# A change to a kernel

A Trainium2 kernel in raw Bass. Each change is traced through the code before it is run; then its result is given, and at the end why.

## The inputs

From the reference program:

~~~python
D_MODEL = 1024
BATCH = 1
SEQ = 256
DEPTH = 2
N_MIXERS = 4
GROUP_WIDTH = D_MODEL // N_MIXERS
HEADS = 4
HEAD_DIM = GROUP_WIDTH // HEADS
CONV_WIDTH = 3
SGU_CHUNK = 128
GLA_KEY_DIM = HEAD_DIM // 2
GLA_GATE_RANK = 16
GLA_GATE_NORMALIZER = 16.0
LA_CHUNK = 16
D_FF = 2816
N_EXPERTS = 8
TOP_K = 2
D_FF_EXPERT = 3584
N_MOD = 6
N_DENSE_LAYERS = (DEPTH + 1) // 2
N_MOE_LAYERS = DEPTH // 2
EPS = 1e-6
PROJ_SIZES = (
    GROUP_WIDTH, GROUP_WIDTH, GROUP_WIDTH,
    GROUP_WIDTH, GROUP_WIDTH,
    HEADS * GLA_KEY_DIM, HEADS * GLA_KEY_DIM, GROUP_WIDTH,
    GLA_GATE_RANK, GROUP_WIDTH,
    GROUP_WIDTH, GROUP_WIDTH, GROUP_WIDTH, GROUP_WIDTH,
)
IN_PROJ_WIDTH = sum(PROJ_SIZES)
N_HEADS = 16
HEAD_DIM_2 = D_MODEL // N_HEADS
HD = N_HEADS * HEAD_DIM_2
ROT_DIM = HEAD_DIM_2 // 4
ROPE_THETA = 500000.0
Q_BLOCK = 128
N_KV_GROUPS = 2
HEADS_PER_GROUP = N_HEADS // N_KV_GROUPS
CMP_LEN = 32
CMP_STRIDE = 16
CMP_HIDDEN = 256
SLC_LEN = 64
SLC_TOPK = 16
WIN = 512
def setup_inputs(seed=0):
    out = dict(first_inputs(seed))
    for name, value in second_inputs(seed + 1).items():
        if name != "x":
            out[name + "_2"] = value
    return out
def setup_inputs(seed=0):
    import zlib
    import numpy as np
    out = dict(_drawn_inputs(seed))
    spreads = {}
    factors = {'norm_ffn_g': 3.015,
     'sgu_norm_g': 8.0,
     'sgu_b': 8.0,
     'gla_b_gate': 5.515,
     'gla_norm_g': 7.513,
     'hgrn_lower_bounds': 3.35,
     'hgrn_norm_g': 8.0,
     'a_norm_2': 4.768,
     'a_b_f_2': 2.891,
     'a_q_gain_2': 8.0,
     'a_k_gain_2': 7.142,
     'kv_norm_2': 8.0,
     'kc_pe_2': 22.148,
     'vc_pe_2': 63.003,
     'kc_gain_2': 8.0,
     'ks_gain_2': 8.0,
     'kw_gain_2': 8.0,
     'b_norm_2': 8.0,
     'b_b_gate_2': 46.884,
     'b_q_gain_2': 8.0,
     'f_norm_2': 2.698,
     'f_conv_b_2': 5.654}
    for name, (base, spread) in spreads.items():
        noise = np.random.default_rng([zlib.crc32(name.encode()), seed]).standard_normal(out[name].shape)
        drawn = base * np.exp(spread * noise) if base else spread * noise
        out[name] = jnp.asarray(drawn.astype(out[name].dtype))
    for name, factor in factors.items():
        out[name] = (out[name] * factor).astype(out[name].dtype)
    return out
~~~

## The kernel

This version passes the check below. Parts that the changes do not touch are left out, as marked.

~~~python
from contextlib import ExitStack
import numpy as np
import concourse.bass as bass
from concourse import mybir
F32 = mybir.dt.float32
I32 = mybir.dt.int32
ALU = mybir.AluOpType
ACT = mybir.ActivationFunctionType
AX = mybir.AxisListType.X
P = 128
T = 256
NT = T // P
D = 1024
KD = D // P
# ... lines 15 to 17 left out
SETW = 3072
NSLOT = 7
# ... lines 20 to 22 left out
N_EXP = 8
# ... lines 24 to 27 left out
NH = 16
AUG = HD + 2
GRP = 2
# ... lines 31 to 39 left out
def _columns():
    at, out = 0, {}
# ... lines 42 to 52 left out
def _rows():
    at, out = 0, {}
    for name, n in [("og", 2 * 512), ("qk_g", 2 * HD), ("kc_g", HD), ("ks_g", HD), ("kw_g", HD),
                    ("bq_g", HD), ("b_bg", 48), ("inv", 8)]:
        out[name] = (at, n)
        at += n
    return out, at
ROW, NROW = _rows()
ADA_SETS = 2 * KD
IN_SETS = 8
# ... lines 63 to 68 stand in the diff
CMP_SETS = 3
BQ_SETS = 3
# ... lines 71 to 77 stand in the diff
def head_at(h):
    return (0, h, 32) if h < 4 else (1 + (h - 4) // 2, (h - 4) % 2, HD)
class Track:
    def __init__(self, eng, sems, own):
        self.e, self.sems, self.own = eng, sems, own
        self.made, self.seen = {}, {}
        self.units = 0
        self.full = 0
    def wait(self, event, n=1):
        self.seen[event] = self.seen.get(event, 0) + n
        self.e.wait_ge(self.sems(event), self.seen[event])
    def count_on(self, ins, event):
        self.made[event] = self.made.get(event, 0) + 1
        ins.then_inc(self.sems(event), 1)
    def done(self, ins, event=None):
        event = event or self.own
        self.count_on(ins, event)
        self.e.wait_ge(self.sems(event), self.made[event])
def program(nc, ins, out, upto=99):
    ctx = ExitStack()
    with ctx:
        def sb(name, shape, dt=F32):
            return ctx.enter_context(nc.sbuf_tensor(name, shape, dt))
        sem_of = {}
        def sems(name):
            if name not in sem_of:
                sem_of[name] = ctx.enter_context(nc.semaphore(name))
            return sem_of[name]
        ring = sb("ring", [P, NSLOT, SETW])
        x = sb("x", [P, NT, D])
        h_t = sb("h_t", [P, 2 * NH * AUG])[:, :]
        ym_t = sb("ym_t", [P, 2 * NH * AUG])[:, :]
        h_aug, y_aug = h_t, ym_t
        h_t = h_t[:, 0:KD * T].rearrange("p (k t) -> p k t", k=KD)
        ym_t = ym_t[:, 0:KD * T].rearrange("p (k t) -> p k t", k=KD)
        yacc_b = sb("yacc", [P, NT * D])[:, :]
        yacc = yacc_b.rearrange("p (a d) -> p a d", a=NT)
        proj = sb("proj", [P, 6144])[:, :]
        gate = sb("gate", [P, 2, D])
        scr = sb("scr", [P, 9400])[:, :]
# ... lines 118 to 121 left out
        ident = sb("ident", [P, P])
        cneg = sb("cneg", [P, P])
# ... lines 124 to 136 left out
        def stat(n, dt=F32):
            at_st[0] += n
            v = st[:, at_st[0] - n:at_st[0]]
            return v if dt == F32 else v.bitcast(dt)
        ssq, ms, rt, rstd = (stat(64) for _ in range(4))
        csil = stat(KD)
        amod = [stat(KD) for _ in range(2)]
        bmod = [stat(KD) for _ in range(2)]
        lb, oml = stat(2), stat(2)
        lbt = stat(8)
        comb = stat(NT * N_EXP).rearrange("p (a e) -> p a e", a=NT)
        lg = stat(NT * N_EXP)
        top8 = stat(NT * 8)
        idx8 = stat(NT * 8, mybir.dt.uint32)
        idxf = stat(NT * 8)
        gap2 = stat(NT * 2)
        nmx = stat(12).rearrange("p (b n) -> p b n", b=3)
        sms = stat(12).rearrange("p (b n) -> p b n", b=3)
        rgs = stat(12).rearrange("p (b n) -> p b n", b=3)
        bnst, mv = stat(12), stat(4)
# ... lines 157 to 162 stand in the diff
        pf = proj[:, 0:FMB * T].rearrange("p (b t) -> p b t", b=FMB)
        pt = proj[:, FMB * T:FMB * T + NT * TMW].rearrange("p (a n) -> p a n", a=NT)
        adac = proj[:, 0:SETW]
        o8 = proj[:, 0:1024].rearrange("p (a n) -> p a n", a=NT)
        vm = proj[:, 1024:2048].rearrange("p (a n) -> p a n", a=2)
        QBDN = 3 * NCH * P
        qbd = scr[:, 0:QBDN + P]
# ... lines 170 to 175 left out
        zc = yacc_b[:, 0:512].rearrange("p (b t) -> p b t", b=2)
        oc = yacc_b[:, 512:1024].rearrange("p (b t) -> p b t", b=2)
        gl = yacc_b[0:16, 1600:1856]
        sgb = proj[:, 0:1024].rearrange("p (j t) -> p j t", j=4)
# ... lines 180 to 185 stand in the diff
        o_tok = yacc
        pb = [qkv[:, 0, i * 512:(i + 1) * 512] for i in range(3)]
        ptb = [qkv[:, 1, i * 512:(i + 1) * 512] for i in range(3)]
        kvt = scr[:, 4096:5120].rearrange("p (a n) -> p a n", a=NT)
        kk_t = scr[0:HD, 5120:6144].rearrange("p (b g t) -> p b g t", b=2, g=GRP)
        xr = scr[:, 6144:7168].rearrange("p (b g t) -> p b g t", b=2, g=GRP)
        hid, hid2 = (scr[:, 7168 + 120 * i:7288 + 120 * i] for i in range(2))
# ... lines 193 to 203 left out
        bank = [ctx.enter_context(nc.psum_tensor(f"bank{i}", [P, 512], F32)) for i in range(8)]
        def slot(n):
            return ring[:, n % NSLOT, :]
        def landed(e, n, it=0, k=0):
            v = 16 * (n // NSLOT + 1)
            e.wait_ge(sems(f"landed{n % NSLOT}"), v + it if k else v)
        block = ctx.enter_context(nc.Block())
        at = {}
# ... lines 212 to 223 left out
        def _(sp):
# ... lines 225 to 227 left out
            for j in range(NSLOT):
                sp.dma_start(ring[:, j, :], w[j]).then_inc(sems(f"landed{j}"), 16)
            turns = last // NSLOT - 1
            with sp.Fori(0, turns) as i:
                for j in range(NSLOT):
                    sp.wait_ge(sems(f"free{j}"), i + 1)
                    sp.dma_start(ring[:, j, :], w[bass.ds((i + 1) * NSLOT + j, 1)].rearrange("a p n -> (a p) n")
                                 ).then_inc(sems(f"landed{j}"), 16)
            for j in range(last - NSLOT * (turns + 1)):
                sp.wait_ge(sems(f"free{j}"), turns + 1)
                sp.dma_start(ring[:, j, :], w[NSLOT * (turns + 1) + j]).then_inc(sems(f"landed{j}"), 16)
# ... lines 239 to 242 left out
        def _(pool):
# ... lines 244 to 268 left out
            for e in range(N_EXP):
                g.done(pool.memset(iota8[:, e:e + 1], float(e)))
            g.done(pool.memset(ones1, 1.0))
            g.done(pool.memset(sct[:, :, :], 0.0))
            g.count_on(pool.memset(qbd, 0.0), "consts")
            for l in range(DEPTH if upto >= 3 else 1):
# ... lines 275 to 280 stand in the diff
            mm = nc.tensor.matmul
            def take():
                if g.units >= 4:
                    pe.wait_ge(sems("evacuated"), g.units - 3)
                g.units += 1
                return bank[(g.units - 1) % 4]
            def filled(ins):
                ins.then_inc(sems("filled"), 1)
            def release(ins, n):
                ins.then_inc(sems(f"free{n % NSLOT}"), 1)
            def all_out():
                pe.wait_ge(sems("evacuated"), g.units)
            def to_features(src, tiles=KD):
                for u in range(tiles // 2):
                    b = take()
                    for k in range(2):
                        for t in range(NT):
# ... lines 298 to 306 stand in the diff
                    pe.wait_ge(sems(f"free{n % NSLOT}"), n // NSLOT + 1)
                    b = take()
                    for j in range(2 * KD):
                        last = mm(b[:, j:j + 1], adac[:, j * P:(j + 1) * P], ones[:, 0:1], start=True, stop=True)
                    filled(last)
                    for hh in range(2):
                        b = take()
# ... lines 314 to 326 left out
            def mixers(l):
# ... lines 328 to 371 left out
                for t in range(NT):
                    for blk in range(3):
                        b = take()
                        hs, kd = heads(blk)
# ... lines 376 to 427 left out
            def ffn_group(n0, s0, g0, nsteps, dn, ds_, dg):
                def hidden(j):
                    n = n0 + j
                    pe.wait_ge(sems(f"landed{n % NSLOT}"), 16 * (n // NSLOT + 1) + 16 * dn)
                    if not (isinstance(ds_, int) and s0 + j + ds_ < 3):
                        pe.wait_ge(sems("act_ready"), s0 + j - 2 + ds_)
                    b = bank[j % 4]
                    w = slot(n)[:, 0:2 * KD * P].rearrange("p (u k f) -> p u k f", u=2, k=KD)
                    for u in range(2):
                        for k in range(KD):
                            last = mm(b[:, u * T:(u + 1) * T], w[:, u, k, :], h_t[:, k, :],
                                      start=(k == 0), stop=(k == KD - 1))
                    last.then_inc(sems("hidden_full"), 1)
                def output(j):
                    n = n0 + j
                    pe.wait_ge(sems("act_ready"), s0 + j + 1 + ds_)
                    if j == 0 and not (isinstance(dg, int) and g0 + dg == 0):
                        pe.wait_ge(sems("y_out"), 4 * (g0 + dg))
                    for t in range(NT):
                        for hh in range(2):
                            last = mm(bank[4 + 2 * t + hh][:, :], actb[:, j % 4, t * P:(t + 1) * P],
                                      slot(n)[:, 2 * KD * P + hh * 512:2 * KD * P + (hh + 1) * 512],
                                      start=(j == 0), stop=(j == nsteps - 1))
                    release(last, n)
                for j in range(nsteps):
                    hidden(j)
                    if j:
                        output(j - 1)
                output(nsteps - 1)
            def ffn(n0, s0, g0):
# ... lines 458 to 461 left out
                k = NSLOT * DENSE_GROUPS
                ffn_group(n0 + k, s0 + k, g0 + DENSE_GROUPS, DENSE_SETS - k, 0, 0, 0)
            def moe(n0):
                all_out()
                for t in range(NT):
                    b = take()
                    for k in range(KD):
# ... lines 469 to 478 stand in the diff
                        scores(i)
                    if 1 <= i <= units:
                        turn(i - 1)
                    if i >= 2:
                        values(i - 2)
            def forgetting():
# ... lines 485 to 512 left out
                def scores(i):
# ... lines 514 to 517 left out
                    L = P * (t + 1)
# ... lines 519 to 544 left out
            def shared_kv():
# ... lines 546 to 562 left out
                for which in range(2):
                    for m in range(2):
                        b = take()
                        for part in range(2):
                            for i in range(16):
# ... lines 568 to 571 left out
                                wt = slot(n)[:, (tile % 12) * 256 + m * P:(tile % 12) * 256 + (m + 1) * P]
# ... lines 573 to 605 left out
            def sparse():
# ... lines 607 to 628 left out
                def scores(i):
                    t, h = i // NH, i % NH
                    gg = h // (NH // GRP)
                    L = P * (t + 1)
# ... lines 633 to 636 left out
                    for kind in range(2):
                        if t:
                            mm(b[:, kind * T:kind * T + t * P], qh, kk_t[:, kind, gg, 0:t * P], start=True, stop=True)
                        dg = slice(kind * T + t * P, kind * T + L)
# ... lines 641 to 675 left out
            for l in range(DEPTH):
                if upto < (3 if l else 1):
                    break
                ada(l)
                norm_t()
                mixers(l)
# ... lines 682 to 688 stand in the diff
                    moe(at["ffn", 1])
            if upto >= 5:
                norm_t()
                forgetting()
                out_product(at["aout"])
                norm_t()
# ... lines 695 to 706 left out
        def _(dve):
            g = Track(dve, sems, "dve_step")
            v = nc.vector
            def full():
                g.full += 1
                g.units += 1
                dve.wait_ge(sems("filled"), g.full)
                return bank[(g.units - 1) % 4]
            def full_by_set(n):
                g.units += 1
                dve.wait_ge(sems(f"free{n % NSLOT}"), n // NSLOT + 1)
                return bank[(g.units - 1) % 4]
            def out_of(ins):
                g.done(ins, "evacuated")
            def rstd_of(p, n, scale):
                g.done(v.tensor_scalar(ms[0:p, 0:n], ssq[0:p, 0:n], scale, EPS, ALU.mult, ALU.add), "ms_ready")
                g.wait("rt_ready")
                g.done(v.reciprocal(rstd[0:p, 0:n], rt[0:p, 0:n]))
# ... lines 725 to 734 stand in the diff
                    for k in range(2):
                        f = 2 * u + k
                        src = bk[:, k * T:(k + 1) * T]
                        if b is None:
                            i = v.tensor_scalar(h_t[:, f, :], src, a[:, f:f + 1], None, ALU.mult)
                        else:
                            i = v.tensor_scalar(h_t[:, f, :], src, a[:, f:f + 1], b[:, f:f + 1], ALU.mult, ALU.add)
                        if k:
                            out_of(i)
                        else:
                            g.done(i)
# ... lines 746 to 749 left out
            def ada(l):
                for half in range(2):
                    for k in range(KD):
# ... lines 753 to 760 left out
                        i.then_inc(sems(f"free{n % NSLOT}"), 1)
                        dve.wait_ge(sems(f"free{n % NSLOT}"), n // NSLOT + 1)
                    bk = full()
# ... lines 764 to 774 left out
            def mixers(l):
                for s in range(IN_SETS):
                    n = at["in", l] + s
                    for blk in range(3):
                        fb = 3 * s + blk
                        if fb < FMB:
                            bk = full_by_set(n) if blk == 2 else full()
                            out_of(v.tensor_copy(pf[:, fb, :], bk[:, 0:T]))
                    if 3 * s + 2 >= FMB:
                        w, lo = (P, 0) if s == 4 else (COLS, P + (s - 5) * COLS)
                        for t in range(NT):
                            bk = full_by_set(n) if t == NT - 1 else full()
# ... lines 787 to 811 left out
                bk = full()
# ... lines 813 to 849 left out
                for t in range(NT):
                    for blk in range(3):
                        hs, kd = heads(blk)
# ... lines 853 to 862 left out
                        bk = bank[g.units % 4]
# ... lines 864 to 900 left out
            def out_product(n0, gated):
                n = n0 + OUT_SETS - 1
                dve.wait_ge(sems(f"free{n % NSLOT}"), n // NSLOT + 1)
                for t in range(NT):
                    for hh in range(2):
                        hs = slice(hh * 512, (hh + 1) * 512)
                        src = bank[4 + 2 * t + hh][:, :]
                        if gated:
                            g.done(v.tensor_tensor(yacc[:, t, hs], src, gate[:, 0, hs], ALU.mult))
                            src = yacc[:, t, hs]
                        g.done(v.tensor_tensor(x[:, t, hs], x[:, t, hs], src, ALU.add),
                               "x_ready" if t == NT - 1 and hh == 1 else None)
            def ffn_group(n0, s0, g0, nsteps, dn, ds_, dg, conv=None, cf=None):
                turn = 0 if isinstance(ds_, int) else dg
                for j in range(nsteps):
                    n = n0 + j
                    if conv is not None:
                        dve.wait_ge(sems("pre_g"), conv + j + 1 + ds_)
                        bk = bank[j % 4]
                        for tap in (1, 0):
                            d = 2 - tap
                            if tap == 0:
                                dve.wait_ge(sems("tap1"), 2 * (conv + j + 1 + ds_))
                            for u, buf in ((0, cgb), (1, cvb)):
                                wk = cols[:, bass.ds(cf(tap, u, j), 1)]
                                v.scalar_tensor_tensor(
                                    out=buf[:, j % 4, d:T], in0=bk[:, u * T:(u + 1) * T - d], scalar=wk,
                                    in1=buf[:, j % 4, d:T], op0=ALU.mult, op1=ALU.add
                                ).then_inc(sems("tap1" if tap else ("cg_ready", "cv_ready")[u]), 1)
                        dve.wait_ge(sems("cv_ready"), conv + j + 1 + ds_)
                    dve.wait_ge(sems("sg_ready"), s0 + j + 1 + ds_)
                    if not (isinstance(ds_, int) and s0 + j + ds_ < 3):
                        m = n - 3
                        dve.wait_ge(sems(f"free{m % NSLOT}"), m // NSLOT + 1 + turn)
                    second = bank[j % 4][:, T:2 * T] if conv is None else cvb[:, j % 4, :]
                    v.tensor_tensor(actb[:, j % 4, :], second, sgb[:, j % 4, :], ALU.mult
# ... lines 937 to 954 stand in the diff
                if gated:
                    for t in range(NT):
                        g.done(v.tensor_tensor(yacc[:, t, :], yacc[:, t, :], gate[:, 1, :], ALU.mult))
                g.done(v.tensor_tensor(x[:, :, :], x[:, :, :], yacc, ALU.add), last_event)
            def ffn(n0, s0, g0, conv=None, l=0, gated=False, last_event="x_ready"):
                g.done(v.memset(yacc_b, 0.0))
                def cf(tap, u, j, i=0):
# ... lines 962 to 972 left out
            def moe(n0):
# ... lines 974 to 976 left out
                for t in range(NT):
                    ts_ = slice(t * N_EXP, (t + 1) * N_EXP)
                    g.done(v.max(top8[:, ts_], lg[:, ts_]))
                    g.done(v.max_index(idx8[:, ts_], top8[:, ts_], lg[:, ts_]))
                g.done(v.tensor_copy(idxf, idx8))
                for t in range(NT):
                    g.done(v.tensor_tensor(gap2[:, t:t + 1], top8[:, 8 * t + 1:8 * t + 2], top8[:, 8 * t:8 * t + 1],
                                           ALU.subtract), "gap_ready" if t else None)
                g.wait("expgap_ready")
# ... lines 986 to 1003 stand in the diff
                g.done(v.tensor_tensor(dst, dst, gain[0:p, :].unsqueeze(1).to_broadcast([p, heads_, HD]), ALU.mult))
            def forgetting():
                for s in range(IN_SETS):
                    n = at["ain"] + s
                    for t in range(NT):
                        bk = full_by_set(n) if t == NT - 1 else full()
# ... lines 1010 to 1016 left out
                bk = full()
# ... lines 1018 to 1030 left out
                for t in range(NT):
                    for which, dst in ((0, hv), (1, yv)):
                        src = qkv[:, t, which * D:(which + 1) * D].rearrange("p (h v) -> p h v", v=HD)
# ... lines 1034 to 1040 left out
                for i in range(NT * NH + 2):
# ... lines 1042 to 1046 left out
                    if 1 <= i <= NT * NH:
                        k = i - 1
                        L = P * (k // NH + 1)
# ... lines 1050 to 1085 left out
            def shared_kv():
                n = at["kv"]
                for which in range(2):
                    bk = full()
                    src = bk[0:HD, :].rearrange("p (g t) -> p g t", g=GRP)
                    g.done(v.tensor_copy(xr[0:HD, which, :, :], src))
                    out_of(v.tensor_copy(xr[HD:P, which, :, 0:T - 1], src[:, :, 1:T]))
                for t in range(NT):
                    bk = full_by_set(n) if t else full()
                    out_of(v.tensor_copy(kvt[:, t, 0:P], bk[:, 0:P]))
                for t in range(NT):
                    bk = full_by_set(n + 1) if t else full()
                    out_of(v.tensor_copy(kvt[:, t, P:P + COLS], bk[:, 0:COLS]))
                for which in range(2):
                    for m in range(2):
                        if which == 1 and m == 1:
                            bk = full_by_set(at["cmp"] + CMP_SETS - 1)
# ... lines 1103 to 1140 left out
            def sparse():
                for s in range(BQ_SETS):
                    n = at["bq"] + s
                    w = COLS if s < 2 else 256
                    for t in range(NT):
                        bk = full_by_set(n) if t else full()
# ... lines 1147 to 1165 left out
                for i in range(NT * NH + 2):
                    if i < NT * NH:
# ... lines 1168 to 1170 left out
                        L = P * (t + 1)
# ... lines 1172 to 1177 left out
                    if 1 <= i <= NT * NH:
                        k = i - 1
                        L = P * (k // NH + 1)
# ... lines 1181 to 1183 left out
                    if i >= 2:
# ... lines 1185 to 1190 left out
                        bk = full()
# ... lines 1192 to 1224 left out
            for l in range(DEPTH):
# ... lines 1226 to 1228 left out
                    g.wait("csil_ready")
                ada(l)
                norm(amod[0], bmod[0])
                mixers(l)
# ... lines 1233 to 1239 stand in the diff
                    moe(at["ffn", 1])
            if upto >= 4:
                norm_stats()
                dve.wait_ge(sems("ld_final"), 16)
                for t in range(NT):
                    g.done(v.tensor_scalar(x[:, t, :], x[:, t, :], rstd[:, t:t + 1], None, ALU.mult))
# ... lines 1246 to 1257 left out
                g.done(v.tensor_copy(pev, ones1), "x_ready")
# ... lines 1259 to 1267 left out
        def _(act):
# ... lines 1269 to 1273 left out
            def norm(wait=True):
                if wait:
                    g.wait("x_ready")
                for t in range(NT):
                    g.done(a(yacc[:, t, :], x[:, t, :], ACT.Square, accum_out=ssq[:, t:t + 1]),
                           "ssq_ready" if t == NT - 1 else None)
                root(P, NT)
            def mixers(l):
# ... lines 1282 to 1291 left out
                g.done(a(ks, bmid, ACT.Exp, scale=-1.0), "exp_ready")
                g.wait("bl_ready")
                g.done(a(la, la, ACT.Exp))
                g.done(a(dec, bsum.rearrange("p b (c i) -> p b c i", i=CH)[:, :, :, CH - 1], ACT.Exp))
# ... lines 1296 to 1308 stand in the diff
                                  bias=cols[:, bass.ds(cb(u, j), 1)], scale=cols[:, bass.ds(cf(2, u, j), 1)])
# ... lines 1310 to 1316 stand in the diff
                def cb(u, j, i=0):
                    return COL["f_cb"][0] + l * 44 + 22 * u + j + i
                ffn_group(s0, NSLOT, 0, conv, cf, cb)
                with act.Fori(1, DENSE_GROUPS) as i:
                    ffn_group(s0, NSLOT, NSLOT * i, conv, lambda p, q, r: cf(p, q, r, NSLOT * i),
                              lambda q, r: cb(q, r, NSLOT * i))
# ... lines 1323 to 1325 left out
            act.dma_start(x[:, :, :], ins["x"].rearrange("b (a p) d -> p (b a) d", p=P)).then_inc(sems("ld_x"), 16)
            act.dma_start(cols[:, :], ins["cols"]).then_inc(sems("ld_cols"), 16)
            act.dma_start(rows[:, :], ins["rows"]).then_inc(sems("ld_rows"), 16)
            act.dma_start(posi, ins["pos"]).then_inc(sems("ld_pos"), 16)
            def load_layer(l):
# ... lines 1331 to 1333 left out
                act.dma_start(ws[:, :, :], ins["sgu_w"][l]).then_inc(sems(f"ld_ws{l}"), 16)
                act.dma_start(bs[:, :, :], ins["sgu_b"][l]).then_inc(sems(f"ld_ws{l}"), 16)
# ... lines 1336 to 1341 left out
            for l in range(DEPTH):
                if upto < (3 if l else 1):
                    break
                if l:
                    g.wait("x_ready")
                    load_layer(l)
                norm(wait=False)
# ... lines 1349 to 1351 left out
                g.wait("x_ready")
                if l:
                    act.dma_start(gate[:, 0, :], ins["final_g"].to_broadcast([P, D])).then_inc(sems("ld_final"), 16)
                norm(wait=False)
                if l == 0:
                    ffn(FFN_AT[0][0])
                else:
# ... lines 1359 to 1365 stand in the diff
                norm()
                g.wait("z_ready")
                g.done(a(fa, fz, ACT.Abs))
# ... lines 1369 to 1371 left out
                for i in range(NT * NH):
                    L = P * (i // NH + 1)
# ... lines 1374 to 1386 left out
            if upto >= 7:
# ... lines 1388 to 1391 left out
                for i in range(NT * NH):
                    L = P * (i // NH + 1)
# ... lines 1394 to 1469 left out
    for name, src in (("mix_g", "norm_mix_g"), ("ffn_g", "norm_ffn_g"), ("b_ada", "b_ada"), ("conv_w", "conv_w"),
                      ("sgu_g", "sgu_norm_g"), ("gla_bg", "gla_b_gate"), ("hgrn_lb", "hgrn_lower_bounds"),
                      ("a_norm", "a_norm_2"), ("kv_norm", "kv_norm_2"), ("b_norm", "b_norm_2"),
                      ("f_norm", "f_norm_2"), ("f_cw", "f_conv_w_2"), ("f_cb", "f_conv_b_2")):
# ... lines 1474 to 1522 left out
    ins = {k: nc.dram_tensor(f"in_{k}", a.shape, mybir.dt.from_np(a.dtype), kind="ExternalInput").ap()
           for k, a in arrays.items()}
# ... lines 1525 to 1528 left out
~~~

## The check

Each version is built for the chip and then run in the instruction-level simulator with its race detector on. The run must end, and the outputs must be finite and agree with the reference within bounds. A version can fail by a data race, a semaphore race, a deadlock, NaN or inf, wrong values, a read of memory that it has not written, or a refusal by the build. The simulator fills memory that was never written with NaN and refuses most reads of bytes that still belong to an earlier tile. The race detector takes semaphore waits and drains, with what follows from them, as order. Queue order serves between TensorE's matmuls and transposes, except in the row-tile case below; on another engine it does not order a compute instruction's write after an earlier compute instruction's read, whatever the distance. It also counts as data races, when nothing orders them, two engines on one PSUM bank and 32-partition quadrant, reads included; two matmuls from different row tiles of one tiling mode into one bank and quadrant; and two Pool instructions in which different Q7 cores both read or both write the same 16 partitions, the cores being counted from each operand's start partition. A wait on an engine's compute instruction covers its earlier compute instructions. Most reads of SBUF or PSUM bytes last written under another tensor's name are refused, padding included.

## Change 1, to the kernel above

~~~diff
--- before.py
+++ after.py
@@ -63,6 +63,7 @@
 OUT_SETS = 3
 DENSE_SETS = F_DENSE // P
 EXP_SETS = F_EXPERT // P
+CAP = P
 DENSE_GROUPS = DENSE_SETS // NSLOT
 QG = EXP_SETS // NSLOT
 KV_SETS = 2
@@ -71,7 +72,7 @@
 N_SETS = (DEPTH * (ADA_SETS + IN_SETS + OUT_SETS) + DENSE_SETS + N_EXP * EXP_SETS
           + IN_SETS + OUT_SETS + DENSE_SETS + KV_SETS + CMP_SETS + BQ_SETS + OUT_SETS + DENSE_SETS)
 FFN_AT = [(0, 0), (DENSE_SETS, DENSE_GROUPS + 1)]
-FFN_AT.append((FFN_AT[1][0] + N_EXP * EXP_SETS, FFN_AT[1][1] + N_EXP * QG))
+FFN_AT.append((FFN_AT[1][0] + N_EXP * EXP_SETS, FFN_AT[1][1]))
 FFN_AT.append((FFN_AT[2][0] + DENSE_SETS, FFN_AT[2][1] + DENSE_GROUPS + 1))
 def heads(blk):
     return ([0, 1, 2, 3], 32) if blk == 0 else ([2 + 2 * blk, 3 + 2 * blk], HD)
@@ -157,6 +158,7 @@
         ones1 = stat(1)
         posi, posf = stat(3, I32), stat(3)
         pev = stat(1)
+        many = stat(1, I32)
         assert at_st[0] <= 512
         ones = sb("ones", [P, P])
         iota8 = sb("iota8", [P, N_EXP])
@@ -180,6 +182,19 @@
         actb = proj[:, 1024:2048].rearrange("p (j t) -> p j t", j=4)
         cgb = proj[:, 2048:3072].rearrange("p (j t) -> p j t", j=4)
         cvb = proj[:, 3072:4096].rearrange("p (j t) -> p j t", j=4)
+        xn_moe = proj[:, 4096:6144].rearrange("p (a d) -> p a d", a=NT)
+        hg = scr[:, 0:KD * CAP].rearrange("p (k s) -> p k s", k=KD)
+        pick, wpick = (scr[:, 1024 + 256 * i:1280 + 256 * i].rearrange("p (a s) -> p a s", a=NT) for i in range(2))
+        spread = scr[:, 1536:1792]
+        yg = scr[:, 1792:2816]
+        iota_s = scr[:, 2816:2944]
+        place, sel, combx, late = (scr[:, 2944 + 18 * i:2962 + 18 * i].rearrange("p (a e) -> p a e", a=NT)
+                                   for i in range(4))
+        onehot = scr[:, 3016:3024]
+        most = scr[:, 3024:3025]
+        counts = scr[:, 3026:3034]
+        late_w = scr[:, 4096:4096 + SETW]
+        before = scr[:, 7168:7296]
         qkv = proj.rearrange("p (a n) -> p a n", a=NT)
         q_t = scr[0:AUG, 0:4096].rearrange("p (h t) -> p h t", h=NH)
         k_t = scr[0:AUG, 4096:8192].rearrange("p (h t) -> p h t", h=NH)
@@ -275,6 +290,14 @@
                 pool.wait_ge(sems(f"ld_ws{l}"), 32)
                 g.count_on(pool.affine_select(out=ws[:, :, :], in_=ws[:, :, :], compare_op=ALU.is_ge, fill=0.0,
                                             base=0, pattern=[[0, 4], [1, P]], channel_multiplier=-1), "ws_ready")
+            if upto >= 4:
+                g.wait("many_ready")
+                with pool.If(pool.value_load(many[0:1, :], min_val=0, max_val=1)):
+                    with pool.Fori(0, N_EXP * EXP_SETS) as i:
+                        pool.wait_ge(sems("late_free"), i)
+                        pool.dma_start(late_w, ins["stream"][bass.ds(i + at["ffn", 1], 1)]
+                                       .rearrange("a p n -> (a p) n")).then_inc(sems("late_landed"), 16)
+                pool.nop()
         @block.tensor
         def _(pe):
             g = Track(pe, sems, "pe_step")
@@ -298,9 +321,9 @@
                             last = nc.tensor.transpose(b[:, (2 * k + t) * P:(2 * k + t + 1) * P],
                                                        src(t, 2 * u + k), ident[:, :])
                     filled(last)
-            def norm_t():
+            def norm_t(xn=yacc):
                 g.wait("xn_ready")
-                to_features(lambda t, k: yacc[:, t, k * P:(k + 1) * P])
+                to_features(lambda t, k: xn[:, t, k * P:(k + 1) * P])
             def ada(l):
                 for half in range(2):
                     n = at["ada", l] + KD * half + KD - 1
@@ -469,10 +492,96 @@
                         last = mm(b[:, 0:N_EXP], h_t[:, k, t * P:(t + 1) * P], col("router", k * N_EXP, N_EXP),
                                   start=(k == 0), stop=(k == KD - 1))
                     filled(last)
+                g.wait("sel_ready")
+                b = take()
+                mm(b[:, 0:8], before[:, :], sel[:, 0, 0:N_EXP], start=True, stop=True)
+                mm(b[:, 8:16], before[:, :], sel[:, 1, 0:N_EXP], start=True, stop=False)
+                mm(b[:, 8:16], ones[:, :], sel[:, 0, 0:N_EXP], start=False, stop=True)
+                for t in range(NT):
+                    mm(b[:, 16:24], ones[:, :], sel[:, t, 0:N_EXP], start=(t == 0), stop=(t == 1))
+                filled(mm(b[:, 128:256], ones[:, :], before[:, :], start=True, stop=True))
+                def gather(e1):
+                    for u in (1, 0):
+                        if u == 0 and not isinstance(e1, int):
+                            pe.wait_ge(sems("spread_out"), e1)
+                        if u == 1 and not isinstance(e1, int):
+                            pe.wait_ge(sems("scatter_out"), 2 * (e1 - 1))
+                        for k in range(4):
+                            for t in range(NT):
+                                f = 4 * u + k
+                                last = mm(bank[6 + u][:, k * CAP:(k + 1) * CAP], xn_moe[:, t, f * P:(f + 1) * P],
+                                          pick[:, t, :], start=(t == 0), stop=(t == 1))
+                        last.then_inc(sems("gather_full"), 1)
+                def group(n0, q, e):
+                    s0 = FFN_AT[1][0]
+                    def hidden(j):
+                        n = n0 + j
+                        pe.wait_ge(sems(f"landed{n % NSLOT}"), 16 * (n // NSLOT + 1) + 16 * q)
+                        pe.wait_ge(sems("act_ready"), s0 + j - 2 + NSLOT * q)
+                        if j == 0:
+                            pe.wait_ge(sems("gather_out"), 2 * e + 2)
+                        b = bank[j % 4]
+                        w = slot(n)[:, 0:2 * KD * P].rearrange("p (u k f) -> p u k f", u=2, k=KD)
+                        for u in range(2):
+                            for k in range(KD):
+                                last = mm(b[:, u * CAP:(u + 1) * CAP], w[:, u, k, :], hg[:, k, :],
+                                          start=(k == 0), stop=(k == KD - 1))
+                        last.then_inc(sems("hidden_full"), 1)
+                    def output(j):
+                        n = n0 + j
+                        pe.wait_ge(sems("act_ready"), s0 + j + 1 + NSLOT * q)
+                        if j == 0:
+                            pe.wait_ge(sems("yg_out"), 2 * q)
+                            pe.wait_ge(sems("scatter_out"), 2 * e)
+                        for hh in range(2):
+                            last = mm(bank[4 + hh][:, :], actb[:, j % 4, 0:CAP],
+                                      slot(n)[:, 2 * KD * P + hh * 512:2 * KD * P + (hh + 1) * 512],
+                                      start=(j == 0), stop=(j == NSLOT - 1))
+                        release(last, n)
+                    for j in range(NSLOT):
+                        hidden(j)
+                        if j > 1:
+                            output(j - 2)
+                    output(NSLOT - 2)
+                    output(NSLOT - 1)
                 all_out()
-                s0, g0 = FFN_AT[1]
-                with pe.Fori(0, N_EXP * QG) as i:
-                    ffn_group(n0, s0, g0, NSLOT, i, NSLOT * i, i)
+                pe.wait_ge(sems("pick_ready"), 2)
+                gather(0)
+                with pe.Fori(0, N_EXP) as e:
+                    with pe.Fori(0, QG) as i:
+                        group(n0, QG * e + i, e)
+                    pe.wait_ge(sems("pick_ready"), 4 * e + 6)
+                    for t in range(NT):
+                        last = nc.tensor.transpose(bank[6][:, t * P:(t + 1) * P], wpick[:, t, :], ident[:, :])
+                    last.then_inc(sems("spread_full"), 1)
+                    gather(e + 1)
+                    pe.wait_ge(sems("yg_out"), 2 * QG * (e + 1))
+                    for t in range(NT):
+                        if t:
+                            pe.wait_ge(sems("gather_out"), 2 * e + 4)
+                        for hh in range(2):
+                            last = mm(bank[4 + 2 * t + hh][:, :], spread[:, t * P:(t + 1) * P],
+                                      yg[:, hh * 512:(hh + 1) * 512], start=True, stop=True)
+                        last.then_inc(sems("scatter_full"), 1)
+                g.wait("many_ready")
+                with pe.If(pe.value_load(many[0:1, :], min_val=0, max_val=1)):
+                    with pe.Fori(0, N_EXP * EXP_SETS) as i:
+                        pe.wait_ge(sems("late_landed"), 16 * (i + 1))
+                        w = late_w[:, 0:2 * KD * P].rearrange("p (u k f) -> p u k f", u=2, k=KD)
+                        for u in range(2):
+                            for k in range(KD):
+                                last = mm(bank[0][:, u * T:(u + 1) * T], w[:, u, k, :], h_t[:, k, :],
+                                          start=(k == 0), stop=(k == KD - 1))
+                        last.then_inc(sems("late_hidden"), 1)
+                        pe.wait_ge(sems("late_act"), i + 1)
+                        pe.wait_ge(sems("late_out"), 4 * i)
+                        for t in range(NT):
+                            for hh in range(2):
+                                last = mm(bank[4 + 2 * t + hh][:, :], actb[:, 0, t * P:(t + 1) * P],
+                                          late_w[:, 2 * KD * P + hh * 512:2 * KD * P + (hh + 1) * 512],
+                                          start=True, stop=True)
+                        last.then_inc(sems("late_free"), 1)
+                pe.nop()
             def attention(units, scores, turn, values):
                 for i in range(units + 2):
                     if i < units:
@@ -682,7 +791,7 @@
                 out_product(at["out", l])
                 if upto < (4 if l else 2):
                     break
-                norm_t()
+                norm_t(xn_moe if l else yacc)
                 if l == 0:
                     ffn(at["ffn", 0], *FFN_AT[0])
                 else:
@@ -725,10 +834,11 @@
             def norm_stats():
                 g.wait("ssq_ready")
                 rstd_of(P, NT, 1.0 / D)
-            def norm(a, b=None):
+            def norm(a, b=None, xn=None):
+                xn = yacc if xn is None else xn
                 norm_stats()
                 for t in range(NT):
-                    g.done(v.tensor_scalar(yacc[:, t, :], x[:, t, :], rstd[:, t:t + 1], None, ALU.mult),
+                    g.done(v.tensor_scalar(xn[:, t, :], x[:, t, :], rstd[:, t:t + 1], None, ALU.mult),
                            "xn_ready" if t == NT - 1 else None)
                 for u in range(KD // 2):
                     bk = full()
@@ -937,18 +1047,13 @@
                                     ).then_inc(sems("act_ready"), 1)
                 n = n0 + nsteps - 1
                 dve.wait_ge(sems(f"free{n % NSLOT}"), n // NSLOT + 1 + turn)
-            def group_out(g0, dg, weight=None):
+            def group_out(g0, dg):
                 if not (isinstance(dg, int) and g0 + dg == 0):
                     dve.wait_ge(sems("y_out"), 4 * (g0 + dg))
                 for t in range(NT):
                     for hh in range(2):
                         hs = slice(hh * 512, (hh + 1) * 512)
-                        if weight is None:
-                            i = v.tensor_tensor(yacc[:, t, hs], bank[4 + 2 * t + hh][:, :], yacc[:, t, hs], ALU.add)
-                        else:
-                            i = v.scalar_tensor_tensor(out=yacc[:, t, hs], in0=bank[4 + 2 * t + hh][:, :],
-                                                       scalar=comb[:, t, bass.ds(weight, 1)],
-                                                       in1=yacc[:, t, hs], op0=ALU.mult, op1=ALU.add)
+                        i = v.tensor_tensor(yacc[:, t, hs], bank[4 + 2 * t + hh][:, :], yacc[:, t, hs], ALU.add)
                         i.then_inc(sems("y_out"), 1)
             def ffn_end(groups, gated, last_event="x_ready"):
                 dve.wait_ge(sems("y_out"), 4 * groups)
@@ -986,18 +1091,112 @@
                 g.done(v.tensor_scalar(gap2[:, 2:4], gap2[:, 0:2], 1.0, None, ALU.add))
                 g.done(v.reciprocal(gap2[:, 2:4], gap2[:, 2:4]))
                 g.done(v.tensor_tensor(gap2[:, 0:2], gap2[:, 0:2], gap2[:, 2:4], ALU.mult))
-                for t in range(NT):
-                    g.done(v.tensor_scalar(comb[:, t, :], iota8[:, :], idxf[:, 8 * t:8 * t + 1],
-                                           gap2[:, 2 + t:3 + t], ALU.is_equal, ALU.mult))
-                    g.done(v.tensor_scalar(top8[:, 0:8], iota8[:, :], idxf[:, 8 * t + 1:8 * t + 2],
-                                           gap2[:, t:t + 1], ALU.is_equal, ALU.mult))
-                    g.done(v.tensor_tensor(comb[:, t, :], comb[:, t, :], top8[:, 0:8], ALU.add))
+                g.done(v.memset(combx, 0.0))
+                g.done(v.memset(place, -1.0))
+                g.done(v.tensor_scalar(before, cneg[:, :], 0.0, None, ALU.is_lt))
+                for t in range(NT):
+                    for r in range(2):
+                        at_ = idxf[:, 8 * t + r:8 * t + r + 1]
+                        wt = gap2[:, 2 + t:3 + t] if r == 0 else gap2[:, t:t + 1]
+                        if r == 0:
+                            g.done(v.tensor_scalar(sel[:, t, 0:N_EXP], iota8[:, :], at_, None, ALU.is_equal))
+                            g.done(v.tensor_scalar(combx[:, t, 0:N_EXP], sel[:, t, 0:N_EXP], wt, None, ALU.mult))
+                        else:
+                            g.done(v.tensor_scalar(onehot, iota8[:, :], at_, None, ALU.is_equal))
+                            g.done(v.scalar_tensor_tensor(out=combx[:, t, 0:N_EXP], in0=onehot, scalar=wt,
+                                                          in1=combx[:, t, 0:N_EXP], op0=ALU.mult, op1=ALU.add))
+                            g.done(v.tensor_tensor(sel[:, t, 0:N_EXP], sel[:, t, 0:N_EXP], onehot, ALU.add),
+                                   "sel_ready" if t else None)
+                bk = full()
+                g.done(v.tensor_copy(iota_s, bk[:, 128:256]))
+                g.done(v.tensor_copy(counts, bk[:, 16:24]))
+                for t in range(NT):
+                    i = v.scalar_tensor_tensor(out=place[:, t, 0:N_EXP], in0=bk[:, 8 * t:8 * t + 8], scalar=1.0,
+                                               in1=sel[:, t, 0:N_EXP], op0=ALU.add, op1=ALU.mult)
+                    if t:
+                        out_of(i)
+                    else:
+                        g.done(i)
+                for t in range(NT):
+                    g.done(v.tensor_scalar(place[:, t, 0:N_EXP], place[:, t, 0:N_EXP], -1.0, None, ALU.add))
+                    g.done(v.scalar_tensor_tensor(out=late[:, t, 0:N_EXP], in0=place[:, t, 0:N_EXP],
+                                                  scalar=CAP - 0.5, in1=combx[:, t, 0:N_EXP],
+                                                  op0=ALU.is_gt, op1=ALU.mult))
+                g.done(v.tensor_reduce(most, counts, AX, ALU.max))
+                g.done(v.tensor_scalar(many, most, CAP + 0.5, None, ALU.is_gt), "many_ready")
                 g.done(v.memset(yacc_b, 0.0))
-                s0, g0 = FFN_AT[1]
-                with dve.Fori(0, N_EXP * QG) as i:
-                    ffn_group(n0, s0, g0, NSLOT, i, NSLOT * i, i)
-                    group_out(g0, i, i // QG)
-                ffn_end(g0 + N_EXP * QG, True)
+                def picks(e):
+                    for t in range(NT):
+                        v.tensor_scalar(pick[:, t, :], iota_s, place[:, t, bass.ds(e, 1)], None, ALU.is_equal
+                                        ).then_inc(sems("pick_ready"), 1)
+                def gathered():
+                    for u in (1, 0):
+                        for k in range(4):
+                            f = 4 * u + k
+                            i = v.tensor_scalar(hg[:, f, :], bank[6 + u][:, k * CAP:(k + 1) * CAP],
+                                                amod[1][:, f:f + 1], bmod[1][:, f:f + 1], ALU.mult, ALU.add)
+                            i.then_inc(sems("gather_out" if k == 3 else "gather_part"), 1)
+                def wait_gather(e):
+                    dve.wait_ge(sems("gather_full"), 2 * e + 2)
+                picks(0)
+                wait_gather(0)
+                gathered()
+                s0 = FFN_AT[1][0]
+                with dve.Fori(0, N_EXP) as e:
+                    for t in range(NT):
+                        v.tensor_scalar(wpick[:, t, :], iota_s, place[:, t, bass.ds(e, 1)],
+                                        combx[:, t, bass.ds(e, 1)], ALU.is_equal, ALU.mult
+                                        ).then_inc(sems("pick_ready"), 1)
+                    picks(e + 1)
+                    dve.wait_ge(sems("scatter_full"), 2 * e)
+                    v.memset(yg, 0.0).then_inc(sems("yg_clear"), 1)
+                    with dve.Fori(0, QG) as i:
+                        q = QG * e + i
+                        for j in range(NSLOT):
+                            dve.wait_ge(sems("sg_ready"), s0 + j + 1 + NSLOT * q)
+                            m = n0 + j - 3
+                            dve.wait_ge(sems(f"free{m % NSLOT}"), m // NSLOT + 1 + q)
+                            v.tensor_tensor(actb[:, j % 4, 0:CAP], bank[j % 4][:, CAP:2 * CAP], sgb[:, j % 4, 0:CAP],
+                                            ALU.mult).then_inc(sems("act_ready"), 1)
+                        n = n0 + NSLOT - 1
+                        dve.wait_ge(sems(f"free{n % NSLOT}"), n // NSLOT + 1 + q)
+                        dve.wait_ge(sems("yg_out"), 2 * q)
+                        dve.wait_ge(sems("yg_clear"), e + 1)
+                        for hh in range(2):
+                            hs = slice(hh * 512, (hh + 1) * 512)
+                            v.tensor_tensor(yg[:, hs], bank[4 + hh][:, :], yg[:, hs], ALU.add
+                                            ).then_inc(sems("yg_out"), 1)
+                    dve.wait_ge(sems("spread_full"), e + 1)
+                    v.tensor_copy(spread, bank[6][:, 0:NT * P]).then_inc(sems("spread_out"), 1)
+                    wait_gather(e + 1)
+                    gathered()
+                    for t in range(NT):
+                        dve.wait_ge(sems("scatter_full"), 2 * e + t + 1)
+                        for hh in range(2):
+                            hs = slice(hh * 512, (hh + 1) * 512)
+                            v.tensor_tensor(yacc[:, t, hs], bank[4 + 2 * t + hh][:, :], yacc[:, t, hs], ALU.add
+                                            ).then_inc(sems("scatter_out" if hh else "scatter_part"), 1)
+                dve.wait_ge(sems("scatter_out"), 2 * N_EXP)
+                dve.wait_ge(sems("scatter_part"), 2 * N_EXP)
+                with dve.If(dve.value_load(many[0:1, :], min_val=0, max_val=1)):
+                    with dve.Fori(0, N_EXP * EXP_SETS) as i:
+                        dve.wait_ge(sems("late_silu"), i + 1)
+                        v.tensor_tensor(actb[:, 0, :], bank[0][:, T:2 * T], sgb[:, 0, :], ALU.mult
+                                        ).then_inc(sems("late_act"), 1)
+                        dve.wait_ge(sems("late_free"), i + 1)
+                        dve.wait_ge(sems("late_out"), 4 * i)
+                        for t in range(NT):
+                            for hh in range(2):
+                                hs = slice(hh * 512, (hh + 1) * 512)
+                                v.scalar_tensor_tensor(out=yacc[:, t, hs], in0=bank[4 + 2 * t + hh][:, :],
+                                                       scalar=late[:, t, bass.ds(i // EXP_SETS, 1)],
+                                                       in1=yacc[:, t, hs], op0=ALU.mult, op1=ALU.add
+                                                       ).then_inc(sems("late_out"), 1)
+                    dve.wait_ge(sems("late_out"), 4 * N_EXP * EXP_SETS)
+                dve.nop()
+                for t in range(NT):
+                    g.done(v.tensor_tensor(yacc[:, t, :], yacc[:, t, :], gate[:, 1, :], ALU.mult))
+                g.done(v.tensor_tensor(x[:, :, :], x[:, :, :], yacc, ALU.add), "x_ready")
             def head_norm(dst, src, p, heads_, idx, gain, width):
                 r = rstd[0:p, idx:idx + heads_].unsqueeze(2).to_broadcast([p, heads_, HD])
                 g.done(v.tensor_tensor(dst, src, r, ALU.mult))
@@ -1233,7 +1432,7 @@
                 out_product(at["out", l], True)
                 if upto < (4 if l else 2):
                     break
-                norm(amod[1], bmod[1])
+                norm(amod[1], bmod[1], xn_moe if l else None)
                 if l == 0:
                     ffn(at["ffn", 0], *FFN_AT[0], gated=True)
                 else:
@@ -1296,13 +1495,13 @@
                 g.done(a(bsum, bsum, ACT.Exp), "exp2_ready")
                 g.done(a(pt[:, :, R8:R8 + 512], pt[:, :, R8:R8 + 512], ACT.Silu), "r_ready")
                 root(P, 16)
-            def ffn_group(s0, nsteps, ds_, conv=None, cf=None, cb=None):
+            def ffn_group(s0, nsteps, ds_, conv=None, cf=None, cb=None, width=T):
                 for j in range(nsteps):
                     act.wait_ge(sems("hidden_full"), s0 + j + 1 + ds_)
                     if not (isinstance(ds_, int) and s0 + j + ds_ < 3):
                         act.wait_ge(sems("act_ready"), s0 + j - 2 + ds_)
                     bk = bank[j % 4]
-                    src = bk[:, 0:T]
+                    src = bk[:, 0:width]
                     if conv is not None:
                         for u, buf in ((0, cgb), (1, cvb)):
                             i = a(buf[:, j % 4, :], bk[:, u * T:(u + 1) * T], ACT.Identity,
@@ -1310,7 +1509,7 @@
                             i.then_inc(sems("pre_g" if u else "pre_v"), 1)
                         act.wait_ge(sems("cg_ready"), conv + j + 1 + ds_)
                         src = cgb[:, j % 4, :]
-                    a(sgb[:, j % 4, :], src, ACT.Silu).then_inc(sems("sg_ready"), 1)
+                    a(sgb[:, j % 4, 0:width], src, ACT.Silu).then_inc(sems("sg_ready"), 1)
             def ffn(s0, conv=None, l=0):
                 def cf(tap, u, j, i=0):
                     return COL["f_cw"][0] + (l * 3 + tap) * 44 + 22 * u + j + i
@@ -1359,7 +1558,14 @@
                     g.wait("gap_ready")
                     g.done(a(gap2[:, 0:2], gap2[:, 0:2], ACT.Exp), "expgap_ready")
                     with act.Fori(0, N_EXP * QG) as i:
-                        ffn_group(FFN_AT[1][0], NSLOT, NSLOT * i)
+                        ffn_group(FFN_AT[1][0], NSLOT, NSLOT * i, width=CAP)
+                    g.wait("many_ready")
+                    with act.If(act.value_load(many[0:1, :], min_val=0, max_val=1)):
+                        with act.Fori(0, N_EXP * EXP_SETS) as i:
+                            act.wait_ge(sems("late_hidden"), i + 1)
+                            act.wait_ge(sems("late_act"), i)
+                            a(sgb[:, 0, :], bank[0][:, 0:T], ACT.Silu).then_inc(sems("late_silu"), 1)
+                    act.nop()
             if upto >= 4:
                 norm()
             if upto >= 5:
~~~

### Trace

1. The diff, hunk by hunk.
- `CAP = 128`. `FFN_AT[2]` keeps the group base of `FFN_AT[1]`.
- `many`: one int32 stat column.
- `xn_moe` is proj 4096:6144. In scr: `hg` 0:1024, `pick`/`wpick` 1024:1536, `spread` 1536:1792, `yg` 1792:2816, `iota_s` 2816:2944, four 2x9 tables 2944:3016, `onehot`, `most`, `counts` up to 3034, `late_w` 4096:7168, `before` 7168:7296.
- Pool: a conditional loop of 224 DMAs into `late_w`.
- PE: `norm_t(xn)`, rank matmuls, gather, expert groups, transposes, scatter, conditional late pass.
- DVE: `norm(xn)`, `group_out` without weights, the whole new `moe`.
- ACT: `width` in `ffn_group`, conditional late Silu.

2. Constants. EXP_SETS = 28, QG = 4, so 32 groups of 7 sets. DENSE_SETS = 22 and DENSE_GROUPS = 3 give `FFN_AT[1] = (22, 4)` and `FFN_AT[2] = (246, 4)`. The experts no longer increment `y_out`, which stands at 4*4 = 16 after the first dense FFN; the next dense FFN waits for 4*4 = 16. The base change matches. The stat columns add up to about 453, under 512.

3. Overlaps. The groups use `sgb` proj 0:1024 and `actb` 1024:2048; `xn_moe` starts at 4096. In scr, `late_w` ends at 4096+3072 = 7168, where `before` begins. Does anything persistent lie there? `q_t` and `k_t` later overwrite scr 0:8192 and `qbd` served only the mixers, whose last run precedes this, so nothing printed must survive. Old readers are behind `out_product`'s free wait and `ssq_ready` before DVE writes.

4. Rank matmuls. `sel_ready` is counted once, on the last DVE write of `sel`, and covers `before`. In the bank, columns 8:16 get start=True, then start=False. By the Trainium skill's PSUM page the first clears bits of the whole bank and sets its own; the second adds. Columns 0:8 are finished, so their data stay. Columns 16:24 do the same. No two groups are open together. One `take`, one `filled`, one `out_of` (t = 1): counts match `full()`.
Is `cneg` oriented rightly? Its fill is left out. If entries with column > row are negative, `before[k,m]` is 1 for k < m, and `ones.T @ before` gives 0..127. If reversed, ranks and iota are still a consistent permutation, so slots remain unique. The result stands either way. The fill of all 128 columns of `ones` is left out as well.

5. Tables. `place` = (rank+1)*sel - 1, giving -1 where unselected. Column 8 keeps -1 from the memset, since the subtraction covers 0:8. At e = 7, `picks(8)` reads column 8: in bounds, written, matches nothing. `late` takes weights where place > 127.5; `many` is 1 when any count exceeds 128.5. Capacity overflow is thus handled, not dropped.

6. `pick_ready`: 2 after `picks(0)`, plus 4 per trip. PE waits 2 for gather(0), 6 at e=0, 18 at e=3, 34 at e=7, equal to 2+4(e+1). May DVE overwrite `pick` while gather reads? The write of `picks(e+1)` follows `wait_gather(e)` from the previous trip (2 at e=0, 8 at e=3). `wpick` is rewritten after `spread_full >= e`. Both closed.

7. Group pipeline. PE order is hidden 0,1,2, output 0, hidden 3, output 1, up to hidden 6, output 4,5,6. Bank 0 for the next group's j=0 was used by step 4; the wait s0-2+7q means step 4 of group q-1 is done. j=1 waits for step 5, j=2 for step 6, j=3 for new step 0, which is past old step 3. `actb`: j=0 rewrites slot 0, read by output 4 of the previous group, set n0-3; the DVE wait on `m = n0+j-3` names exactly it. Does the two-step lag deadlock? DVE step 3 waits for output(0), which needs only step 0; step 6 waits for output(3), issued before hidden(6). First group: m = n0-3 is the first of three out sets, already released. Closed. ACT reads columns 0:128 and DVE reads 128:256 of the same bank only after `sg_ready`, so they do not collide.

8. Accumulation. Banks 4 and 5 are restarted at j=0 after `yg_out >= 2q` and `scatter_out >= 2e`. At q=5, e=1: 10 and 2; DVE has produced 2*5 and 2. DVE adds into `yg` after the free of set 6, `yg_out >= 2q` and `yg_clear >= e+1`, so its own read-after-write is waited for. `yg` is cleared after `scatter_full >= 2e`, all earlier scatters.

9. Banks 6 and 7, where overlap is tightest. At trip e PE transposes `wpick` into bank 6. Last readers: gathered(e), waited through `gather_out >= 2e+2` in hidden(0), and scatter(e-1), t=1, waited through `scatter_out >= 2e`. Gather(e+1) then starts with bank 7, free by the same waits, while DVE copies `spread` from bank 6. Its u=0 part overwrites bank 6 only after `spread_out >= e+1`. DVE reads both after `gather_full >= 2e+4`. Scatter t=0 writes 4 and 5 after `yg_out >= 8(e+1)`; t=1 writes 6 and 7 after `gather_out >= 2e+4`. The `gather_part` increments precede `gather_out` on DVE and are covered. No collision at e=0, 3 or 7.

10. Cycle check between them: DVE finishes the fourth group, waits `spread_full`, copies, waits for the gather, converts, waits scatter. PE supplies these in that order and each PE wait needs an earlier DVE item. No cycle. `hg` is rewritten after gather(e+1), which follows every hidden matmul of e in PE order. `yacc` across experts: DVE reads it after a scatter that PE issued behind `scatter_out >= 2e`, which covers the earlier writes.

11. Arithmetic. Gather: features x slots from [token, feature] and [token, slot], then modulation. Empty slots become `bmod`, finite, and `spread` holds zero for them. Scatter contracts over slots with the weights in `spread`. `gate` is applied once after all.

12. Late branch. The PE write of bank 0 follows output(6)'s `act_ready`; banks 4 to 7 follow `late_act`, which DVE raises after `scatter_out` and `scatter_part` reach 16. The DMA of i waits `late_free >= i`; PE waits 16(i+1), with one transfer in flight. `late_out >= 4i` orders both PSUM reuse and the `yacc` update. `sgb` is guarded by `late_act >= i`, `actb` by `late_free >= i+1`. h_t still holds all 256 tokens' features. DVE drains with 896 before gating. All four engines read the same `many`, after `many_ready` or DVE's own wait. The Trainium skill does not say how an engine loads a register from SBUF; legality of `value_load` on PE rests on the builder.

13. Tail. PE releases each of 224 sets once, so SP's stream is unchanged. DVE raises `x_ready` once, as `ffn_end` did. PE's next takes use banks 0 to 3, already read; banks 4 to 7 wait behind the next `xn_ready`. DVE's read of `cneg` is behind Pool's constants if the omitted PE start waits `consts`; that line is left out.

14. Weighing. No fault was found in the printed lines. The riskiest new access is gather(e+1) into bank 6 just after the transposed weights, closed by `pe.wait_ge(sems("spread_out"), e1)`. Remaining doubt lies in the register loads with `If` and in unseen constants. The forecast is that the version passes.

Verdict before the run: it passes the check (chance of passing: 80 in 100).

### Result

The version passed the check.

## Why change 1 passed

A near version failed with a data race:

~~~text
RaceCondition: Single-core race (core 0)
WRITE(scr) without proper synchronization with prior op READ(scr) which is Pool_sequencer instruction #46, but this WRITE is only synchronized with Pool_sequencer instructions through #45.
Prior Instruction I-198 :  PL TensorLoad wait:S[many_ready]>=1 out=[R[Pool_tmp_load_scr_197]] in=[dt.int32@scr_set+3025:[[9400, 1], [1, 1]]] 
Current Instruction I-6427 : DVE TensorTensor wait:S[dve_step]>=270 out=[dt.float32@scr_set+2048:[[9400, 128], [1, 2048]]] in=[dt.float32@proj_set+3072:[[6144, 128], [1, 2048]], dt.float32@proj_set+3072:[[6144, 128], [1, 2048]]] op=AluOpType.mult  update:S[dve_step]++1
~~~

From that version to this one:

~~~diff
--- before.py
+++ after.py
@@ -159,4 +159,5 @@
         posi, posf = stat(3, I32), stat(3)
         pev = stat(1)
+        many = stat(1, I32)
         assert at_st[0] <= 512
         ones = sb("ones", [P, P])
@@ -191,5 +192,5 @@
                                    for i in range(4))
         onehot = scr[:, 3016:3024]
-        most, many = scr[:, 3024:3025], scr[:, 3025:3026].bitcast(I32)
+        most = scr[:, 3024:3025]
         counts = scr[:, 3026:3034]
         late_w = scr[:, 4096:4096 + SETW]
~~~

The easiest break is the lifetime of the branch flag. DVE raises `many_ready` on writing `many`. Pool then runs `pool.value_load(many[0:1, :], min_val=0, max_val=1)`, and no printed line makes a later Pool instruction signal DVE when the branch is skipped. DVE therefore runs on through the experts and later stages with no order against that read.

`many = stat(1, I32)` keeps this safe: the word lies in the stat tile, in its own column after `pev`, and the only printed write to it is the `many_ready` one.

The near version had `most, many = scr[:, 3024:3025], scr[:, 3025:3026].bitcast(I32)`. Its message names Pool's TensorLoad at scr+3025 and a later DVE TensorTensor writing scr from 2048 for 2048 elements, that is 2048:4096, which covers 3025. DVE's order with Pool reached only instruction #45 and the load is #46. The input, proj+3072 for 2048 elements, is the first 2048 of the 3072 columns of the second token tile of `qkv`, so the writer is likely a squaring for a later stage's norm; its line is left out. The rule, an unordered write after another engine's read, comes from the check and the message.

On a chip. No chip run of this version is shown, and a pass in the simulator leaves that open.

The trace in hindsight. The forecast was right, but the trace did not close the real risk. Step 12 checked that every load of `many` follows its write and never asked who next writes those bytes; step 14 ranked a PSUM access riskiest. Steps 6 to 10 carried the forecast, and their counts recompute correctly.

Step 3 is false in "`q_t` and `k_t` later overwrite scr 0:8192": both views cover rows `0:AUG` only. It therefore does not show that nothing persistent lay in the other rows.

Steps 4 and 13 rested on left-out lines (`cneg`, `ones`, the PE start), step 12 on the builder. The pass settles that the register loads and `If` build, and that the simulator finds no missing order there. The pass by itself does not show whether the overflow branch was taken.

To carry over. When several engines load a branch flag from SBUF, check the next writer of those bytes as well as the first: a load on an engine that signals nothing afterwards needs a word that no later stage's scratch view covers.
